# A change to a kernel

A Trainium2 kernel in raw Bass. Each change is traced through the code before it is run; then its result is given, and at the end why.

## The inputs

From the reference program:

~~~python
D_MODEL = 1024
BATCH = 1
SEQ = 1024
DEPTH = 2
DEC_BATCH = 8
DEC_SEQ = 8
PAST_LEN = 8192
PAGE_SIZE = 128
GLA_HEADS = 4
GLA_DK = 32
GLA_DV = 64
GLA_WIDTH = GLA_HEADS * GLA_DV
GLA_LOWRANK = 16
GLA_GATE_TAU = 16.0
GLA_CHUNK = 32
LRU_WIDTH = 256
LRU_BLOCKS = 4
LRU_BLOCK_W = LRU_WIDTH // LRU_BLOCKS
CONV_WIDTH = 4
LRU_C = 8.0
MLA_HEADS = 8
MLA_NOPE = 64
MLA_ROPE = 32
MLA_V = 64
MLA_WIDTH = MLA_HEADS * MLA_V
MLA_Q_LORA = 256
MLA_KV_LORA = 128
ROPE_THETA = 10000.0
ATTN_Q_BLOCK = 128
MIX_WIDTH = GLA_WIDTH + LRU_WIDTH + MLA_WIDTH
D_FF = -(-8 * D_MODEL // (3 * 256)) * 256
DEEPNORM_ALPHA = (2.0 * DEPTH) ** 0.25
DEEPNORM_BETA = (8.0 * DEPTH) ** -0.25
IN_SIZES = (GLA_HEADS * GLA_DK, GLA_HEADS * GLA_DK, GLA_WIDTH, GLA_WIDTH, GLA_LOWRANK,
            LRU_WIDTH, LRU_WIDTH, MLA_Q_LORA, MLA_KV_LORA, MLA_ROPE)
IN_COLS = sum(IN_SIZES)
kernel_name = 'hybrid_gla_rglru_mla_deepnorm_adaln_step'
~~~

The reference program's inputs, by name, type and shape:

~~~text
x_prompt: float32 [1, 1024, 1024]
x_sample: float32 [8, 8, 1024]
c_prompt: float32 [1, 1024]
c_sample: float32 [8, 1024]
state_gla: float32 [2, 8, 4, 32, 64]
state_lru: float32 [2, 8, 256]
state_conv: float32 [2, 8, 3, 256]
cache_ckv: float32 [2, 640, 128, 128]
cache_krope: float32 [2, 640, 128, 32]
page_table: int32 [8, 64]
ln_in_g: float32 [1024]
ln_in_b: float32 [1024]
w_ada: float32 [2, 1024, 6144]
b_ada: float32 [2, 6144]
w_in: float32 [2, 1024, 1712]
gla_w_gate: float32 [2, 16, 128]
gla_b_gate: float32 [2, 128]
gla_norm_g: float32 [2, 64]
lru_conv_w: float32 [2, 4, 256]
lru_conv_b: float32 [2, 256]
lru_w_a: float32 [2, 4, 64, 64]
lru_b_a: float32 [2, 256]
lru_w_x: float32 [2, 4, 64, 64]
lru_b_x: float32 [2, 256]
lru_lambda: float32 [2, 256]
mla_q_norm_g: float32 [2, 256]
mla_w_uq: float32 [2, 256, 8, 96]
mla_kv_norm_g: float32 [2, 128]
mla_w_uk: float32 [2, 128, 8, 64]
mla_w_uv: float32 [2, 128, 8, 64]
w_out: float32 [2, 1024, 1024]
ln1_g: float32 [2, 1024]
ln1_b: float32 [2, 1024]
ffn_w_gu: float32 [2, 1024, 5632]
ffn_w_down: float32 [2, 2816, 1024]
ln2_g: float32 [2, 1024]
ln2_b: float32 [2, 1024]
~~~

## The kernel

This version passes the check below. Parts that the changes do not touch are left out, as marked.

~~~python
from contextlib import ExitStack
import numpy as np
import concourse.bass as bass
from concourse import mybir
F32 = mybir.dt.float32
BF16 = mybir.dt.bfloat16
F32R = mybir.dt.float32r
I32 = mybir.dt.int32
ALU = mybir.AluOpType
ACT = mybir.ActivationFunctionType
AX = mybir.AxisListType
P = 128
D = 1024
KD = D // P
DEPTH = 2
TP = 1024
SB, ST = 8, 8
TS = SB * ST
T = TP + TS
NBLK = 9
SMP = NBLK - 1
GROUPS = [(0, 384), (384, 384), (768, 320)]
PAST, PAGE = 8192, 128
H_GLA, DK, DV = 4, 32, 64
LOWRANK = 16
TAU = 16.0
GC = 32
# ... lines 28 to 41 left out
CA = 512
CB = LOWRANK + QL + L + ROPE
B_DQ, B_KV, B_KR = LOWRANK, LOWRANK + QL, LOWRANK + QL + L
Q_ADA, Q_LN1G, Q_LN1B, Q_LN2G, Q_LN2B = 0, 48, 56, 64, 72
# ... lines 46 to 52 stand in the diff
    return P if blk < SMP else TS
def constants(n_phys):
# ... lines 55 to 79 left out
    for b in range(NBLK):
        n = rows(b)
        c[:n, C_RT + b * 32:C_RT + b * 32 + HALF] = cos[b * P:b * P + n]
        c[:n, C_RT + b * 32 + HALF:C_RT + b * 32 + 32] = sin[b * P:b * P + n]
    c[64:96, C_RC:C_RC + T] = np.concatenate([cos.T, cos.T])
# ... lines 85 to 90 stand in the diff
def build(nc, a, out, n_phys):
    ctx = ExitStack()
    with ctx:
        base0 = -(-nc.sbuf_base // 64) * 64
        def at(name, off, shape, dt=F32):
            return nc.alloc_sbuf_tensor_at(name, shape, dt, offset=base0 + off)[:]
        o_xt, o_ht, o_c = 0, KD * T * 4, 2 * KD * T * 4
        XT = at("xT", o_xt, [P, KD, T])
        HT = at("hT", o_ht, [P, KD, T])
        CST = at("consts", o_c, [P, C_N])
# ... lines 101 to 104 left out
        CTT = at("cT", o, [P, KD, 9]); o += up(KD * 36)
        ADA = at("adaT", o, [P, 48, 9]); o += up(48 * 36)
        PRM = at("params", o, [P, Q_N]); o += up(Q_N * 4)
# ... lines 108 to 115 left out
        TMPF = at("ffn_sample_tmp", o, [P, 2, TS]); o += up(2 * TS * 4)
# ... lines 117 to 126 left out
        TOKA = at("gv_gg", o, [P, NBLK, CA]); o += up(NBLK * CA * 4)
# ... lines 128 to 130 left out
        end = nc.sbuf_usable_end - base0
# ... lines 132 to 137 left out
        def bank(i, n=1):
            return PSUM[:, i:i + n, :].rearrange("p b x -> p (b x)")
# ... lines 140 to 143 left out
        def sem(name):
            s = held[-1].enter_context(nc.semaphore(name))
            taken.append(s.num)
            return s
# ... lines 148 to 171 left out
        def bc(ap, n):
            return ap.unsqueeze(len(ap.shape)).to_broadcast(list(ap.shape) + [n])
# ... lines 174 to 212 left out
        def ln_back(g_col, b_col, src, name, modulate=None):
# ... lines 214 to 240 left out
                def _(act):
                    ln_rows(None, None, act, src, tr, st, sq, nm, None)
                    act.wait_ge(xd, 1)
                    back(act, 0, lambda o, i, s, b: act.activation(o, i, ACT.Identity, bias=b, scale=s))
                    if modulate is not None:
                        act.wait_ge(ed, len(gg) // 2)
                        act.wait_ge(ea, len(gg) // 2)
                        for c in range(0, KD, 2):
                            modulate_prompt(act, c, *modulate)
# ... lines 250 to 279 left out
        def residual(eng, lk, done, tmp, ps, c, n, gate):
# ... lines 281 to 290 left out
            ins.then_inc(done, 1)
        def three_passes(pe, o, wh, wl, xh, xl, first, last):
            wh, wl, xh, xl = (v.bitcast(F32R) for v in (wh, wl, xh, xl))
# ... lines 294 to 304 stand in the diff
            v = a[name] if name in a else out[name]
# ... lines 306 to 346 stand in the diff
            items = [("T", m, n) for m in range(6) for n in range(3)]
            items += [("A", b, 0) for b in range(NBLK)] + [("B", b, 0) for b in range(NBLK)]
            s_wi, s_p = [sem(f"w_in_{x}_in") for x in "012345AB"], sem("params_in")
            with nc.Block() as block:
                @block.sync
                def _(sp):
                    for m in range(6):
                        sp.dma_start(WT[:, :, m * P:m * P + P], of("w_in_T")[:, :, m * P:m * P + P]).then_inc(s_wi[m], 16)
                    sp.dma_start(WA, of("w_in_A")).then_inc(s_wi[6], 16)
                    sp.dma_start(WB, of("w_in_B")).then_inc(s_wi[7], 16)
                    sp.dma_start(PRM, of("params")).then_inc(s_p, 16)
                    sp.wait_ge(s_p, 16)
                @block.tensor
                def _(pe):
                    for g, (kind, i, n) in enumerate(items):
                        if kind == "T" and n == 0:
# ... lines 363 to 409 left out
                def _(act):
                    read(act, 0)
                @block.vector
                def _(dve):
                    read(dve, 1)
                @block.gpsimd
                def _(pool):
                    pool.memset(LXP[:, :, 0:3], 0.0)
        o = r2
        XC = at("xc", o, [P, 2, T]); o += up(2 * T * 4)
# ... lines 420 to 423 left out
        WLRU = at("w_lru", o, [P, 2, 2, P]); o += up(4 * P * 4)
# ... lines 425 to 431 left out
        def stage_lru():
            s_in, s_st, s_out = sem("lru_weights_in"), sem("conv_state_placed"), sem("lru_stored")
            s_xc, s_g, s_r, s_sp, s_l, s_e = (sem(x) for x in (
# ... lines 435 to 446 stand in the diff
                    sp.wait_ge(s_out, 32)
                @block.gpsimd
                def _(pool):
                    pool.wait_ge(s_in, 48)
# ... lines 451 to 459 left out
                    for c in range(2):
                        pool.wait_ge(s_r, 4 * (c + 1) + 2 * (c + 1))
# ... lines 462 to 478 stand in the diff
                    lk = chain(act, "lru_act")
                    lk(act.activation(SPL[:, 0, :], PRM[:, Q_LAM:Q_LAM + 2], ACT.Abs))
# ... lines 481 to 490 stand in the diff
                        act.wait_ge(s_l, c + 1)
                        act.activation(LA[:, c], LR[:, c], ACT.Exp, scale=-1.0).then_inc(s_e, 1)
                        act.wait_ge(s_e, 2 * c + 1)
                        act.activation(LR[:, c], LR[:, c], ACT.Tanh).then_inc(s_e, 1)
                    for c in range(2):
                        act.wait_ge(s_f, c + 1)
                        act.activation(LF[:, c], LF[:, c], ACT.Sqrt).then_inc(s_sq, 1)
                    act.activation(LG[:, 0], LG[:, 0], ACT.Gelu_apprx_tanh).then_inc(s_ge, 1)
                    act.activation(LG[:, 1], LG[:, 1], ACT.Gelu_apprx_tanh).then_inc(s_ge, 1)
# ... lines 500 to 505 stand in the diff
                    lk(dve.tensor_scalar(SP8, SP8, LRU_C, None, ALU.mult))
# ... lines 507 to 551 left out
        GB = at("log_forget", o, [P, NBLK, P]); o += up(NBLK * P * 4)
        GX = at("gla_tmp", o, [P, NBLK, H_GLA * DV]); o += up(NBLK * 256 * 4)
        OG = at("gla_o", o, [P, NBLK, H_GLA * DV]); o += up(NBLK * 256 * 4)
        EX = at("gla_exps", o, [P, 5, P]); o += up(5 * P * 4)
        EG = at("gla_chunk_decay", o, [P, 2, 8]); o += up(64)
        QB = at("gla_q_blocks", o, [P, H_GLA, P]); o += up(512 * 4)
        KP = at("gla_k_prime", o, [P, P]); o += up(512)
        Q2 = at("gla_q_inter", o, [P, P]); o += up(512)
        K2 = at("gla_k_inter", o, [P, P]); o += up(512)
# ... lines 561 to 563 left out
        UM = at("gla_update", o, [P, 2, 256]); o += up(2048)
        Q2M = at("gla_q_by_seq", o, [P, SB, TS]); o += up(SB * TS * 4)
        K2M = at("gla_k_by_seq", o, [TS, SB, P]); o += up(SB * P * 4)
# ... lines 567 to 571 left out
        assert o <= end, (o, end)
        def stage_gla():
# ... lines 574 to 584 stand in the diff
                    sp.dma_start(WG, of("gla_w_gate")).then_inc(s_in, 16)
                    sp.dma_start(BG, of("gla_b_gate")).then_inc(s_in, 16)
                    sp.dma_start(GN, of("gla_norm_g").partition_broadcast(P)).then_inc(s_in, 16)
                    sp.wait_ge(s_z, 2)
# ... lines 589 to 594 stand in the diff
                        sp.dma_start(of("gla_prompt")[b, :], SR[b, 0, DV * h:DV * h + DV]).then_inc(s_out, 16)
                        sp.dma_start(of("gla_sample")[b], SS0[b, :, DV * h:DV * h + DV]).then_inc(s_out, 16)
                    sp.wait_ge(s_out, 2 * H_GLA * 16)
                @block.gpsimd
                def _(pool):
                    lk = chain(pool, "gla_pool")
                    pool.memset(QB, 0.0).then_inc(s_z, 1)
                    pool.wait_ge(s_z, 1)
                    pool.memset(SS0, 0.0).then_inc(s_z, 1)
                    pool.wait_ge(s_z, 2)
                    lk(pool.memset(SR[:, 0, :], 0.0))
                    lk(pool.memset(GB[TS:P, SMP, :], 0.0))
                    lk(pool.memset(TOKA[TS:P, SMP, :], 0.0))
                    pool.memset(OG[TS:P, SMP, :], 0.0).then_inc(s_z, 1)
# ... lines 609 to 611 left out
                def _(pe):
                    pe.wait_ge(s_in, 48)
                    for blk in range(NBLK):
                        n = rows(blk)
                        if blk >= 2:
                            pe.wait_ge(s_gc, blk - 1)
# ... lines 618 to 624 stand in the diff
                    for blk in range(NBLK):
                        n, nch = rows(blk), chunks(blk)
                        cg, cl = (C_GP, C_LP) if blk < SMP else (C_GS, C_LS)
                        t0 = blk * P
                        if blk:
                            pe.wait_ge(s_f, blk)
                        pe.matmul(bank(0)[:, 0:2 * n + nch], GB[0:n, blk, :], CST[0:n, cg:cg + 2 * n + nch],
# ... lines 632 to 648 stand in the diff
                        for h in range(H_GLA):
# ... lines 650 to 655 stand in the diff
                                b = slice(GC * c, GC * c + GC)
                                ins = pe.matmul(bank(3)[b, 256:512], Q2[:, b], SR[:, c, :], start=False,
                                                stop=True, skip_group_check=True)
                        else:
                            pe.wait_ge(s_k2, 1)
                            for c in range(nch):
                                ins = pe.matmul(bank(3)[0:n, 256:512], Q2M[:, c, :], SS0[:, c, :], start=False,
# ... lines 663 to 680 stand in the diff
                    lk = chain(act, "gla_act")
                    for blk in range(NBLK):
                        n = rows(blk)
                        act.wait_ge(s_gt, blk + 1)
                        act.copy(GLT[:, blk % 2, 0:n], bank(blk % 2)[0:LOWRANK, 0:n]).then_inc(s_gc, 1)
                    act.wait_ge(s_gp, NBLK)
# ... lines 687 to 693 stand in the diff
                    act.activation(GX[:, :, 0:P], GX[:, :, 0:P], ACT.Ln, bias=1.0).then_inc(s_a, 1)
                    for blk in range(NBLK):
                        n, nch = rows(blk), chunks(blk)
# ... lines 697 to 700 left out
                        act.wait_ge(s_cum, blk + 1)
                        act.activation(EX[:, 2, 0:n], bank(0)[:, n:2 * n], ACT.Exp)
                        act.activation(EG[:, blk % 2, 0:nch], bank(0)[:, 2 * n:2 * n + nch], ACT.Exp)
                        act.activation(EX[0:n, 3, :], bank(1)[0:n, 0:P], ACT.Exp).then_inc(s_e, 1)
# ... lines 705 to 710 stand in the diff
                    for c in range(2):
# ... lines 712 to 718 stand in the diff
                    dve.wait_ge(s_a, 1)
# ... lines 720 to 726 stand in the diff
                    dve.wait_ge(s_in, 48)
                    dve.wait_ge(s_si, 64)
                    dve.wait_ge(s_z, 3)
                    for blk in range(NBLK):
                        n, nch = rows(blk), chunks(blk)
# ... lines 732 to 745 left out
                        if blk == SMP:
                            dve.tensor_tensor(Q2M, Q2[:, 0:n].unsqueeze(1).to_broadcast([P, SB, TS]),
                                              CST[:, C_CS:C_CS + 512].rearrange("p (b t) -> p b t", b=SB), ALU.mult)
                            for b in range(SB):
# ... lines 750 to 756 stand in the diff
                                          ALU.mult).then_inc(s_am, 1)
                        if blk < SMP:
                            dve.wait_ge(s_u, blk + 1)
                            if blk:
# ... lines 761 to 767 stand in the diff
                                                               ALU.mult, ALU.add)
                                if c < nch - 1:
                                    lk(ins)
                            ins.then_inc(s_s, 1)
# ... lines 772 to 774 left out
                        dve.tensor_tensor(OG[0:n, blk, :], OG[0:n, blk, :], bank(3)[0:n, 256:512],
                                          ALU.add).then_inc(s_oc, 1)
                        if blk == SMP:
# ... lines 778 to 784 stand in the diff
                    dve.wait_ge(s_oc, NBLK)
                    lk(dve.tensor_tensor(GX, OG, OG, ALU.mult))
                    dve.tensor_reduce(GS, GX.rearrange("p b (h v) -> p (b h) v", h=H_GLA), AX.X,
                                      ALU.add).then_inc(s_n, 1)
                    dve.wait_ge(s_sg, 1)
                    lk(dve.reciprocal(GS, GS))
                    o4 = OG.rearrange("p b (h v) -> p (b h) v", h=H_GLA)
                    lk(dve.tensor_tensor(o4, o4, bc(GS, DV), ALU.mult))
# ... lines 793 to 798 stand in the diff
        CKS = at("ckv_sample", o, [TS, P]); o += up(512)
# ... lines 800 to 1394 left out
                def _(sp):
                    sp.dma_start(WO, of("w_out")).then_inc(s_w, 16)
                @block.tensor
                def _(pe):
                    pe.wait_ge(s_w, 16)
                    for g, (c, n) in enumerate(gg):
                        t0, w = GROUPS[n]
                        if g >= 8:
                            pe.wait_ge(s_ev, g - 7)
                        for k in range(KD):
                            ins = pe.matmul(bank(g % 8)[:, 0:w], WO[:, k, c * P:c * P + P], HT[:, k, t0:t0 + w],
                                            start=(k == 0), stop=(k == KD - 1))
                        ins.then_inc(s_mm, 1)
                @block.vector
                def _(dve):
                    lk = chain(dve, "out_dve")
                    for g, (c, n) in enumerate(gg):
                        dve.wait_ge(s_mm, g + 1)
                        residual(dve, lk, s_ev, TMPR, bank(g % 8), c, n, M_G1)
        PARTS = [(0, 6), (6, 12), (12, 17), (17, NF)]
        NKU = 6
        NSW = 3
        o = r1
        HH = at("h_hi", o, [P, KD, T]); o += up(KD * T * 4)
        HL = at("h_lo", o_ht, [P, KD, T])
        UH = at("ffn_act_hi", o, [P, NKU, T]); o += up(NKU * T * 4)
# ... lines 1421 to 1427 stand in the diff
            s_w = [sem(f"w_ffn_{i}_in") for i in range(NSW)]
# ... lines 1429 to 1435 stand in the diff
                    pieces += [("g", f, f0, KD), ("u", f, f0, KD)]
                pieces += [("d", c, f0, f1 - f0) for c in range(KD)]
# ... lines 1438 to 1440 left out
            seen, number = {"g": 0, "u": 0, "d": 0}, []
# ... lines 1442 to 1445 left out
            with nc.Block() as block:
                @block.sync
                def _(sp):
                    for i, (kind, c, f0, nk) in enumerate(pieces):
                        if i >= NSW:
                            sp.wait_ge(s_mm, 3 * (i - NSW + 1))
                        if kind == "d":
                            src = a["w_down"][bass.ds(layer[0], 1), c, :, f0:f0 + nk]
                        else:
# ... lines 1455 to 1474 stand in the diff
                        for k in range(nk):
                            if g == 0:
# ... lines 1477 to 1493 stand in the diff
                    for g, (i, n) in enumerate(gg):
# ... lines 1495 to 1498 left out
                def _(act):
                    def split(i):
                        nk = pieces[i][3]
                        act.wait_ge(s_w[i % NSW], 16 * (i // NSW + 1))
                        act.copy(WHI[:, i % NSW, 0:nk].bitcast(F32R), WRAW[:, i % NSW, 0:nk]).then_inc(s_wh, 1)
                    def group(g, i, n):
                        kind, f, f0, _ = pieces[i]
                        t0, w = GROUPS[n]
                        if kind == "g":
# ... lines 1508 to 1514 stand in the diff
                                     UT[:, f - f0, t0:t0 + w]).then_inc(s_uh, 1)
                    for k in range(KD):
                        act.copy(HH[:, k].bitcast(F32R), HT[:, k]).then_inc(s_hh, 1)
                    order(split, group)
                @block.vector
                def _(dve):
                    lk = chain(dve, "ffn_dve")
                    def split(i):
                        nk = pieces[i][3]
                        dve.wait_ge(s_wh, i + 1)
                        dve.tensor_tensor(WLO[:, i % NSW, 0:nk].bitcast(F32R), WRAW[:, i % NSW, 0:nk],
                                          WHI[:, i % NSW, 0:nk], ALU.subtract).then_inc(s_wl, 1)
                    def rest(f, f0, n):
# ... lines 1528 to 1532 left out
                    def group(g, i, n):
                        kind, c, f0, _ = pieces[i]
                        t0, w = GROUPS[n]
# ... lines 1536 to 1542 stand in the diff
                            if n == 2:
                                rest(c, f0, 2)
                        elif kind == "d":
                            dve.wait_ge(s_mm, g + 1)
# ... lines 1547 to 1560 stand in the diff
        with nc.Block() as block:
            @block.sync
            def _(sp):
                sp.dma_start(CST, a["consts"]).then_inc(s_c, 16)
                sp.dma_start(CROW, a["c_rows"]).then_inc(s_c, 16)
                sp.dma_start(IBASE, a["idx_base"]).then_inc(s_c, 16)
                sp.dma_start(PT, a["page_of"]).then_inc(s_c, 16)
                sp.dma_start(Z[:, 0:SMP, :], a["x_prompt"].rearrange("(b p) d -> p b d", p=P)).then_inc(s_c, 16)
                sp.dma_start(Z[0:TS, SMP, :], a["x_sample"]).then_inc(s_c, 16)
                sp.dma_start(PRM[:, Q_LN1G:Q_LN1G + 16], a["ln_in"]).then_inc(s_c, 16)
                sp.wait_ge(s_c, 7 * 16)
            @block.scalar
            def _(act):
                act.wait_ge(s_c, 7 * 16)
                act.activation(SROW, CROW, ACT.Silu).then_inc(s_cv, 1)
            @block.tensor
            def _(pe):
                pe.wait_ge(s_cv, 1)
                for c in range(KD):
                    ins = pe.transpose(bank(0)[:, c * 9:c * 9 + 9], SROW[:, c * P:c * P + P],
                                       CST[0:9, C_ID:C_ID + 9])
                ins.then_inc(s_cv, 1)
# ... lines 1583 to 1610 left out
        with nc.Block() as block:
            @block.tensor
            def _(pe):
                for blk in range(NBLK):
                    n = rows(blk)
                    if blk >= 4:
                        pe.wait_ge(s_yc, blk - 3)
                    for c in range(KD):
                        ins = pe.transpose(bank(2 * (blk % 4), 2)[0:n, c * P:c * P + P],
                                           XT[:, c, blk * P:blk * P + n], ident)
                    ins.then_inc(s_y, 1)
            @block.scalar
            def _(act):
                for blk in range(NBLK):
                    n = rows(blk)
                    act.wait_ge(s_y, blk + 1)
                    act.mul(Z[0:n, blk, :], bank(2 * (blk % 4), 2)[0:n, :], 1.0 / ALPHA).then_inc(s_yc, 1)
            @block.sync
            def _(sp):
                for blk in range(NBLK):
                    n = rows(blk)
                    sp.wait_ge(s_yc, blk + 1)
                    dst = out["y_prompt"][blk * P:blk * P + P, :] if blk < SMP else out["y_sample"]
                    sp.dma_start(dst, Z[0:n, blk, :]).then_inc(s_yo, 16)
                sp.wait_ge(s_yo, NBLK * 16)
def kernel(**inputs):
# ... lines 1637 to 1641 left out
    def chunked(v, n):
# ... lines 1643 to 1654 stand in the diff
        for n in range(4):
# ... lines 1656 to 1660 left out
    arrays = {
# ... lines 1662 to 1665 left out
        "x_prompt": x["x_prompt"][0],
# ... lines 1667 to 1673 stand in the diff
        "w_lru": w_lru,
# ... lines 1675 to 1720 left out
~~~

## The check

Each version is built for the chip and then run in the instruction-level simulator with its race detector on. The run must end, and the outputs must be finite and agree with the reference within bounds. A version can fail by a data race, a semaphore race, a deadlock, NaN or inf, wrong values, a read of memory that it has not written, or a refusal by the build. The simulator fills memory that was never written with NaN and refuses most reads of bytes that still belong to an earlier tile. The race detector takes semaphore waits and drains, with what follows from them, as order. Queue order serves between TensorE's matmuls and transposes, except in the row-tile case below; on another engine it does not order a compute instruction's write after an earlier compute instruction's read, whatever the distance. It also counts as data races, when nothing orders them, two engines on one PSUM bank and 32-partition quadrant, reads included; two matmuls from different row tiles of one tiling mode into one bank and quadrant; and two Pool instructions in which different Q7 cores both read or both write the same 16 partitions, the cores being counted from each operand's start partition. A wait on an engine's compute instruction covers its earlier compute instructions. Most reads of SBUF or PSUM bytes last written under another tensor's name are refused, padding included.

## Change 1, to the kernel above

~~~diff
--- before.py
+++ after.py
@@ -46,7 +46,7 @@
 Q_CW, Q_CB, Q_BA, Q_BX, Q_LAM, Q_N = 80, 88, 90, 92, 94, 96
 M_SH1, M_SC1, M_G1, M_SH2, M_SC2, M_G2 = 0, 8, 16, 24, 32, 40
 C_ID, C_GP, C_LP, C_MP, C_GS, C_LS, C_MS, C_BD = 0, 128, 388, 516, 644, 780, 844, 908
-C_CM, C_ONE, C_SM, C_RT, C_RC, C_CS, C_RM, C_N = 1164, 1292, 1420, 1932, 2220, 3308, 3820, 3828
+C_CM, C_ONE, C_SM, C_RT, C_RC, C_CS, C_RM, C_SEL, C_N = 1164, 1292, 1420, 1932, 2220, 3308, 3820, 3828, 3837
 def up(n):
     return -(-n // 32) * 32
 def rows(blk):
@@ -85,6 +85,7 @@
     c[96:128, C_RC:C_RC + T] = np.concatenate([-sin.T, sin.T])
     c[:, C_CS:C_CS + 512] = (np.arange(512)[None, :] // TS == np.arange(512)[None, :] % TS // ST)
     c[:TS, C_RM:C_RM + SB] = ks[:, None] // ST == np.arange(SB)[None, :]
+    c[:, C_SEL:C_SEL + 9] = i[:, None] % 32 == np.arange(9)[None, :]
     half = (i % 2)[:, None]
     base = np.concatenate([half * NCH + np.arange(NCH)[None, :], half], 1).astype(np.float32)
     return c, base
@@ -294,11 +295,11 @@
             pe.matmul(o, wh, xh, start=first, stop=False)
             pe.matmul(o, wh, xl, start=False, stop=False)
             return pe.matmul(o, wl, xh, start=False, stop=last)
-        def ada_vectors(eng, done, ps):
-            eng.tensor_tensor(ADA, ps[:, 0:48 * 9].rearrange("p (m n) -> p m n", n=9),
-                              bc(PRM[:, Q_ADA:Q_ADA + 48], 9), ALU.add).then_inc(done, 1)
+        def ada_vectors(eng, done, ps, n_m):
+            eng.tensor_tensor(ADA[:, 0:n_m], ps[:, 0:n_m * 9].rearrange("p (m n) -> p m n", n=9),
+                              bc(PRM[:, Q_ADA:Q_ADA + n_m], 9), ALU.add).then_inc(done, 1)
             eng.wait_ge(done, 1)
-            for m in (M_SC1, M_SC2):
+            for m in (M_SC1, M_SC2)[0:1 if n_m <= M_SC2 else 2]:
                 eng.tensor_scalar(ADA[:, m:m + 8, :], ADA[:, m:m + 8, :], 1.0, 1.0 / ALPHA, ALU.add,
                                   ALU.mult).then_inc(done, 1)
         def of(name):
@@ -306,41 +307,78 @@
             names = "abcdefg"[:len(v.shape) - 1]
             return v[bass.ds(layer[0], 1)].rearrange(f"o {' '.join(names)} -> (o {names[0]}) {' '.join(names[1:])}")
         layer = [None]
-        NAR = 4
+        NA1 = 4
         o = r1 + up(NBLK * D * 4)
-        WADA = at("w_ada_ring", o, [P, NAR, 4, KD, P])
-        assert o + NAR * 4 * KD * P * 4 <= end
+        WADA = at("w_ada_first", o, [P, NA1, 4, KD, P]); o += NA1 * 4 * KD * P * 4
+        AV1 = at("ada_rows_first", o, [P, NA1, 512]); o += NA1 * 512 * 4
+        assert o <= end
+        def ada_quarter(pe, acc, src, k):
+            j = k % 4
+            return pe.matmul(acc[32 * j:32 * j + 9], CTT[:, k, :], src, start=(k < 4), stop=(k >= 4))
         def stage_ada():
-            s_w = [sem(f"w_ada_{i}_in") for i in range(NAR)]
-            s_p, s_done, s_add = sem("ada_params_in"), sem("ada_piece_done"), sem("ada_ready")
+            s_w = [sem(f"w_ada_{i}_in") for i in range(NA1)]
+            s_p, s_z, s_acc, s_row = sem("ada_params_in"), sem("ada_banks_zero"), sem("ada_rows_in_psum"), sem("ada_rows_kept")
+            s_done, s_add = sem("ada_turned"), sem("ada_ready")
             def load(eng, par):
-                for j in range(par, 12, 2):
-                    if j >= NAR:
-                        eng.wait_ge(s_done, j - NAR + 1)
-                    eng.dma_start(WADA[:, j % NAR], a["w_ada"][DEPTH - 1, 4 * j:4 * j + 4].rearrange(
-                        "m p k n -> p m k n")).then_inc(s_w[j % NAR], 16)
+                for j in range(par, NA1, 2):
+                    eng.dma_start(WADA[:, j], a["w_ada"][DEPTH - 1, 4 * j:4 * j + 4].rearrange(
+                        "m p k n -> p m k n")).then_inc(s_w[j], 16)
             with nc.Block() as block:
                 @block.sync
                 def _(sp):
+                    load(sp, 0)
                     sp.dma_start(PRM[:, Q_ADA:Q_ADA + 48], a["params"][DEPTH - 1, :, Q_ADA:Q_ADA + 48]).then_inc(s_p, 16)
-                    load(sp, 0)
                 @block.scalar
                 def _(act):
                     load(act, 1)
+                    for j in range(NA1):
+                        act.wait_ge(s_acc, j + 1)
+                        act.copy(AV1[:, j], bank(j)).then_inc(s_row, 1)
                 @block.tensor
                 def _(pe):
-                    for j in range(12):
-                        pe.wait_ge(s_w[j % NAR], 16 * (j // NAR + 1))
+                    pe.wait_ge(s_z, 1)
+                    for j in range(NA1):
+                        pe.wait_ge(s_w[j], 16)
+                        for k in range(KD):
+                            ins = ada_quarter(pe, bank(j).rearrange("p (m n) -> p m n", m=4), WADA[:, j, :, k, :], k)
+                        ins.then_inc(s_acc, 1)
+                    for j in range(NA1):
+                        pe.wait_ge(s_row, j + 1)
                         for m in range(4 * j, 4 * j + 4):
-                            for k in range(KD):
-                                ins = pe.matmul(bank(0)[:, m * 9:m * 9 + 9], WADA[:, j % NAR, m % 4, k, :],
-                                                CTT[:, k, :], start=(k == 0), stop=(k == KD - 1))
-                        ins.then_inc(s_done, 1)
+                            ins = pe.matmul(bank(4)[:, m * 9:m * 9 + 9], AV1[:, j, (m % 4) * P:(m % 4) * P + P],
+                                            CST[:, C_SEL:C_SEL + 9], start=True, stop=True)
+                    ins.then_inc(s_done, 1)
                 @block.vector
                 def _(dve):
+                    dve.memset(bank(0, NA1), 0.0).then_inc(s_z, 1)
                     dve.wait_ge(s_p, 16)
-                    dve.wait_ge(s_done, 12)
-                    ada_vectors(dve, s_add, bank(0))
+                    dve.wait_ge(s_done, 1)
+                    ada_vectors(dve, s_add, bank(4), 4 * NA1)
+        WAN = at("w_ada_pair", o_ht + 4 * T * 4, [P, 2, 2, KD, P])
+        AEV = at("ada_rows", end - 1024, [P, 256])
+        ADA_LRU, ADA_PAIRS = 6, 24
+        def ada_load(eng, pairs, s_aw, s_aa):
+            for q, p in enumerate(pairs):
+                if q >= 2:
+                    eng.wait_ge(s_aa, q - 1)
+                eng.dma_start(WAN[:, q % 2], of("w_ada")[2 * p:2 * p + 2].rearrange(
+                    "m p k n -> p m k n")).then_inc(s_aw[q % 2], 16)
+        def ada_turn(pe, p):
+            for m in (2 * p, 2 * p + 1):
+                ins = pe.matmul(bank(7)[:, m * 9:m * 9 + 9], AEV[:, (m % 2) * P:(m % 2) * P + P],
+                                CST[:, C_SEL:C_SEL + 9], start=True, stop=True)
+            return ins
+        def ada_pair(pe, pairs, q, s_aw, s_ac, s_aa):
+            if q:
+                pe.wait_ge(s_ac, q)
+                ada_turn(pe, pairs[q - 1])
+            pe.wait_ge(s_aw[q % 2], 16 * (q // 2 + 1))
+            for k in range(KD):
+                ins = ada_quarter(pe, bank(6)[:, 0:256].rearrange("p (m n) -> p m n", m=2), WAN[:, q % 2, :, k, :], k)
+            ins.then_inc(s_aa, 1)
+        def ada_keep(act, q, s_aa, s_ac):
+            act.wait_ge(s_aa, q + 1)
+            act.copy(AEV, bank(6)[:, 0:256]).then_inc(s_ac, 1)
         def stage_in():
             s_mm = sem("in_group_done")
             s_ev = (sem("in_read_act"), sem("in_read_dve"))
@@ -435,12 +473,16 @@
                 "xc_ready", "lru_gate_in_psum", "lru_sigmoid_done", "softplus_done", "decay_log", "decay_exp"))
             s_f, s_sq, s_ix, s_h, s_ge, s_hn = (sem(x) for x in (
                 "lru_factor", "lru_root", "lru_ix", "lru_h", "lru_gelu", "lru_last"))
+            s_aw = [sem("w_ada_pair_0_in"), sem("w_ada_pair_1_in")]
+            s_az, s_aa, s_ac, s_at = sem("ada_bank_zero"), sem("ada_rows_in_psum"), sem("ada_rows_kept"), sem("ada_turned")
+            pairs = range(0, ADA_LRU)
             with nc.Block() as block:
                 @block.sync
                 def _(sp):
                     sp.dma_start(WLRU, of("w_lru")).then_inc(s_in, 16)
                     sp.dma_start(CVS, of("conv_state")).then_inc(s_in, 16)
                     sp.dma_start(H0, of("lru_state")).then_inc(s_in, 16)
+                    ada_load(sp, pairs, s_aw, s_aa)
                     sp.wait_ge(s_hn, 2)
                     sp.dma_start(of("conv_out"), CVO).then_inc(s_out, 16)
                     sp.dma_start(of("lru_out"), HN).then_inc(s_out, 16)
@@ -462,17 +504,22 @@
                         pool.tensor_tensor(LI[:, c], LI[:, c], XC[:, c], ALU.mult).then_inc(s_ix, 1)
                 @block.tensor
                 def _(pe):
-                    pe.wait_ge(s_in, 48)
+                    pe.wait_ge(s_az, 1)
                     g = 0
                     for c in range(2):
+                        for q in range(c * ADA_LRU // 2, (c + 1) * ADA_LRU // 2):
+                            ada_pair(pe, pairs, q, s_aw, s_ac, s_aa)
+                        pe.wait_ge(s_in, 48)
                         pe.wait_ge(s_xc, c + 1)
                         for w in range(2):
                             for t0, n in GROUPS:
-                                if g >= 8:
-                                    pe.wait_ge(s_r, g - 7)
-                                pe.matmul(bank(g % 8)[:, 0:n], WLRU[:, w, c, :], XC[:, c, t0:t0 + n],
+                                if g >= 6:
+                                    pe.wait_ge(s_r, g - 5)
+                                pe.matmul(bank(g % 6)[:, 0:n], WLRU[:, w, c, :], XC[:, c, t0:t0 + n],
                                           start=True, stop=True).then_inc(s_g, 1)
                                 g += 1
+                    pe.wait_ge(s_ac, ADA_LRU)
+                    ada_turn(pe, pairs[-1]).then_inc(s_at, 1)
                 @block.scalar
                 def _(act):
                     g = 0
@@ -481,10 +528,12 @@
                     lk(act.activation(SPL[:, 0, :], SPL[:, 0, :], ACT.Exp, scale=-1.0))
                     act.activation(SPL[:, 1, :], SPL[:, 0, :], ACT.Ln, bias=1.0).then_inc(s_sp, 1)
                     for c in range(2):
+                        for q in range(c * ADA_LRU // 2, (c + 1) * ADA_LRU // 2):
+                            ada_keep(act, q, s_aa, s_ac)
                         for dst, b in ((LR, Q_BA), (LI, Q_BX)):
                             for t0, n in GROUPS:
                                 act.wait_ge(s_g, g + 1)
-                                act.activation(dst[:, c, t0:t0 + n], bank(g % 8)[:, 0:n], ACT.Sigmoid,
+                                act.activation(dst[:, c, t0:t0 + n], bank(g % 6)[:, 0:n], ACT.Sigmoid,
                                                bias=PRM[:, b + c:b + c + 1]).then_inc(s_r, 1)
                                 g += 1
                     for c in range(2):
@@ -500,6 +549,7 @@
                 @block.vector
                 def _(dve):
                     lk = chain(dve, "lru_dve")
+                    dve.memset(bank(6), 0.0).then_inc(s_az, 1)
                     dve.wait_ge(s_sp, 1)
                     lk(dve.tensor_scalar(SP8, PRM[:, Q_LAM:Q_LAM + 2], -1.0, 0.0, ALU.mult, ALU.max))
                     lk(dve.tensor_tensor(SP8, SP8, SPL[:, 1, :], ALU.add))
@@ -574,11 +624,15 @@
             s_in, s_si, s_out, s_z = sem("gla_in"), sem("gla_states_in"), sem("gla_stored"), sem("gla_zeroed")
             s_gt, s_gc, s_gp, s_a, s_ab = (sem(x) for x in (
                 "glrT_in_psum", "glrT_copied", "gate_in_psum", "gate_abs_ln", "log_forget_ready"))
-            s_cum, s_cl, s_e, s_f, s_at, s_am, s_o, s_u, s_s = (sem(x) for x in (
+            s_cum, s_cl, s_e, s_f, s_at_, s_am, s_o, s_u, s_s = (sem(x) for x in (
                 "cumulated", "clamped", "gla_exp", "gla_factors", "attn_in_psum", "attn_masked",
                 "gla_o_in_psum", "update_in_psum", "state_ready"))
             s_oc, s_k2, s_n, s_sg, s_og, s_t, s_tc = (sem(x) for x in (
                 "gla_o_copied", "sample_factors", "gla_rms_sum", "gla_silu", "gla_gated", "gla_turned", "gla_turn_read"))
+            s_aw = [sem("w_ada_pair_0_in"), sem("w_ada_pair_1_in")]
+            s_aa, s_ac, s_at, s_av = sem("ada_rows_in_psum"), sem("ada_rows_kept"), sem("ada_turned"), sem("ada_ready")
+            pairs = range(ADA_LRU, ADA_PAIRS)
+            UB = (4, 5, 2)
             with nc.Block() as block:
                 @block.sync
                 def _(sp):
@@ -589,6 +643,7 @@
                     for h in range(H_GLA):
                         sp.dma_start(SS0[DK * h:DK * h + DK, :, DV * h:DV * h + DV],
                                      of("gla_state")[DK * h:DK * h + DK]).then_inc(s_si, 16)
+                    ada_load(sp, pairs, s_aw, s_aa)
                     sp.wait_ge(s_s, SMP + SB)
                     for h in range(H_GLA):
                         b = slice(DK * h, DK * h + DK)
@@ -618,7 +673,7 @@
                         pe.transpose(bank(blk % 2)[0:LOWRANK, 0:n], TOKB[0:n, blk, 0:LOWRANK],
                                      CST[0:n, C_ID:C_ID + n]).then_inc(s_gt, 1)
                         pe.wait_ge(s_gc, blk + 1)
-                        o_ = bank(4 + blk // 4)[0:n, (blk % 4) * P:(blk % 4) * P + P]
+                        o_ = bank(2 + blk // 4)[0:n, (blk % 4) * P:(blk % 4) * P + P]
                         pe.matmul(o_, GLT[:, blk % 2, 0:n], WG, start=True, stop=False)
                         pe.matmul(o_, CST[0:1, C_ONE:C_ONE + n], BG, start=False, stop=True).then_inc(s_gp, 1)
                     pe.wait_ge(s_ab, 1)
@@ -632,17 +687,22 @@
                                   start=True, stop=True)
                         pe.matmul(bank(1)[0:n, 0:P], CST[0:n, cl:cl + n], GB[0:n, blk, :], start=True, stop=True)
                         pe.transpose(bank(1)[0:n, P:2 * P], GKT[:, t0:t0 + n], ident).then_inc(s_cum, 1)
+                        ada_pair(pe, pairs, 2 * blk, s_aw, s_ac, s_aa)
                         pe.wait_ge(s_f, blk + 1)
-                        pe.matmul(bank(2)[0:n, 0:H_GLA * n].rearrange("s (h t) -> s h t", h=H_GLA), KP[:, 0:n],
-                                  QB[:, :, 0:n], start=True, stop=True).then_inc(s_at, 1)
                         if blk:
                             pe.wait_ge(s_s, blk)
+                        def update(c):
+                            b = slice(GC * c, GC * c + GC)
+                            return pe.matmul(bank(4 + c % 2)[:, 256 * (c // 2):256 * (c // 2) + 256], K2[b, :],
+                                             TOKA[b, blk, 0:256], start=True, stop=True)
                         if blk < SMP:
-                            for c in range(nch):
-                                b = slice(GC * c, GC * c + GC)
-                                ins = pe.matmul(bank(4 + c)[:, 0:256], K2[b, :], TOKA[b, blk, 0:256],
-                                                start=True, stop=True)
-                            ins.then_inc(s_u, 1)
+                            update(0)
+                            update(1)
+                        pe.matmul(bank(2)[0:n, 0:H_GLA * n].rearrange("s (h t) -> s h t", h=H_GLA), KP[:, 0:n],
+                                  QB[:, :, 0:n], start=True, stop=True).then_inc(s_at_, 1)
+                        if blk < SMP:
+                            update(2)
+                            update(3).then_inc(s_u, 1)
                         pe.wait_ge(s_am, blk + 1)
                         if blk:
                             pe.wait_ge(s_oc, blk)
@@ -650,6 +710,7 @@
                             pe.matmul(bank(3)[0:n, DV * h:DV * h + DV], AM[0:n, h, 0:n],
                                       TOKA[0:n, blk, DV * h:DV * h + DV], start=(h == 0), stop=True,
                                       skip_group_check=True)
+                        ada_pair(pe, pairs, 2 * blk + 1, s_aw, s_ac, s_aa)
                         if blk < SMP:
                             pe.wait_ge(s_s, blk + 1)
                             for c in range(nch):
@@ -663,18 +724,20 @@
                                                 stop=(c == nch - 1), skip_group_check=True)
                         ins.then_inc(s_o, 1)
                     for c in range(SB):
-                        if c >= 4:
-                            pe.wait_ge(s_s, SMP + 1 + c - 4)
-                        pe.matmul(bank(4 + c % 4)[:, 0:256], K2M[:, c, :], TOKA[0:TS, SMP, 0:256],
+                        if c >= 3:
+                            pe.wait_ge(s_s, SMP + 1 + c - 3)
+                        pe.matmul(bank(UB[c % 3])[:, 0:256], K2M[:, c, :], TOKA[0:TS, SMP, 0:256],
                                   start=True, stop=True).then_inc(s_u, 1)
+                    pe.wait_ge(s_ac, len(pairs))
+                    ada_turn(pe, pairs[-1]).then_inc(s_at, 1)
                     pe.wait_ge(s_og, 1)
                     for c in range(2):
                         for blk in range(NBLK):
                             g = c * NBLK + blk
                             n = rows(blk)
-                            if g >= 8:
-                                pe.wait_ge(s_tc, g - 7)
-                            pe.transpose(bank(g % 8)[:, 0:n], OG[0:n, blk, c * P:c * P + P],
+                            if g >= 6:
+                                pe.wait_ge(s_tc, g - 5)
+                            pe.transpose(bank(g % 6)[:, 0:n], OG[0:n, blk, c * P:c * P + P],
                                          CST[0:n, C_ID:C_ID + n]).then_inc(s_t, 1)
                 @block.scalar
                 def _(act):
@@ -687,7 +750,7 @@
                     act.wait_ge(s_z, 3)
                     for blk in range(NBLK):
                         n = rows(blk)
-                        act.activation(GX[0:n, blk, 0:P], bank(4 + blk // 4)[0:n, (blk % 4) * P:(blk % 4) * P + P],
+                        act.activation(GX[0:n, blk, 0:P], bank(2 + blk // 4)[0:n, (blk % 4) * P:(blk % 4) * P + P],
                                        ACT.Abs)
                     lk(act.copy(GX[TS:P, SMP, 0:P], GB[TS:P, SMP, :]))
                     lk(act.activation(GX[:, :, 0:P], GX[:, :, 0:P], ACT.Exp, scale=-1.0))
@@ -705,6 +768,8 @@
                         act.wait_ge(s_cl, blk + 1)
                         act.activation(EX[:, 1, 0:n], EX[:, 0, 0:n], ACT.Exp, scale=-1.0)
                         act.activation(EX[:, 4, 0:n], EX[:, 0, 0:n], ACT.Exp).then_inc(s_e, 1)
+                        ada_keep(act, 2 * blk, s_aa, s_ac)
+                        ada_keep(act, 2 * blk + 1, s_aa, s_ac)
                     act.wait_ge(s_n, 1)
                     act.activation(GS, GS, ACT.Sqrt, scale=1.0 / DV, bias=EPS[:, 1:2]).then_inc(s_sg, 1)
                     act.activation(TOKA[:, :, 256:512], TOKA[:, :, 256:512], ACT.Silu).then_inc(s_sg, 1)
@@ -712,7 +777,7 @@
                         for blk in range(NBLK):
                             g, n = c * NBLK + blk, rows(blk)
                             act.wait_ge(s_t, g + 1)
-                            act.copy(HT[:, c, blk * P:blk * P + n], bank(g % 8)[:, 0:n]).then_inc(s_tc, 1)
+                            act.copy(HT[:, c, blk * P:blk * P + n], bank(g % 6)[:, 0:n]).then_inc(s_tc, 1)
                 @block.vector
                 def _(dve):
                     lk = chain(dve, "gla_dve")
@@ -720,7 +785,7 @@
                     for blk in range(NBLK):
                         n = rows(blk)
                         ins = dve.scalar_tensor_tensor(
-                            GB[0:n, blk, :], bank(4 + blk // 4)[0:n, (blk % 4) * P:(blk % 4) * P + P], 0.0,
+                            GB[0:n, blk, :], bank(2 + blk // 4)[0:n, (blk % 4) * P:(blk % 4) * P + P], 0.0,
                             GX[0:n, blk, 0:P], ALU.min, ALU.subtract)
                     ins.then_inc(s_ab, 1)
                     dve.wait_ge(s_ab, 1)
@@ -750,7 +815,7 @@
                                 ins = dve.tensor_scalar(K2M[:, b, :], K2[0:TS, :],
                                                         CST[0:TS, C_RM + b:C_RM + b + 1], None, ALU.mult)
                             ins.then_inc(s_k2, 1)
-                        dve.wait_ge(s_at, blk + 1)
+                        dve.wait_ge(s_at_, blk + 1)
                         dve.tensor_tensor(AM[0:n, :, 0:n],
                                           bank(2)[0:n, 0:H_GLA * n].rearrange("s (h t) -> s h t", h=H_GLA),
                                           CST[0:n, cm:cm + n].unsqueeze(1).to_broadcast([n, H_GLA, n]),
@@ -761,7 +826,7 @@
                                 dve.wait_ge(s_o, blk)
                                 lk(dve.tensor_copy(SR[:, 0, :], SR[:, 4, :]))
                             for c in range(nch):
-                                lk(dve.tensor_tensor(UM[:, c % 2, :], bank(4 + c)[:, 0:256],
+                                lk(dve.tensor_tensor(UM[:, c % 2, :], bank(4 + c % 2)[:, 256 * (c // 2):256 * (c // 2) + 256],
                                                      CST[:, C_BD:C_BD + 256], ALU.mult))
                                 ins = dve.scalar_tensor_tensor(SR[:, c + 1, :], SR[:, c, :],
                                                                EG[:, blk % 2, c:c + 1], UM[:, c % 2, :],
@@ -778,7 +843,7 @@
                             lk(dve.tensor_copy(SR[:, 0, :], SR[:, 4, :]))
                             for c in range(nch):
                                 dve.wait_ge(s_u, SMP + c + 1)
-                                lk(dve.tensor_tensor(UM[:, c % 2, :], bank(4 + c % 4)[:, 0:256],
+                                lk(dve.tensor_tensor(UM[:, c % 2, :], bank(UB[c % 3])[:, 0:256],
                                                      CST[:, C_BD:C_BD + 256], ALU.mult))
                                 dve.scalar_tensor_tensor(SS0[:, c, :], SS0[:, c, :], EG[:, blk % 2, c:c + 1],
                                                          UM[:, c % 2, :], ALU.mult, ALU.add).then_inc(s_s, 1)
@@ -793,6 +858,8 @@
                     lk(dve.tensor_tensor(o4, o4, GN.unsqueeze(1).to_broadcast([P, NBLK * H_GLA, DV]), ALU.mult))
                     dve.wait_ge(s_sg, 2)
                     dve.tensor_tensor(OG, OG, TOKA[:, :, 256:512], ALU.mult).then_inc(s_og, 1)
+                    dve.wait_ge(s_at, 1)
+                    ada_vectors(dve, s_av, bank(7), 48)
         o = r1
         QLAT = at("q_latT", o, [P, SB, H, ST]); o += up(TS * H * 4)
         QRB = at("q_rope_blocks", o, [P, SB, 4, H, ST]); o += up(SB * 4 * 64 * 4)
@@ -1421,7 +1488,6 @@
         UT, UL = at("ffn_act", o, [P, NKU, T]), at("ffn_act_lo", o, [P, NKU, T]); o += up(NKU * T * 4)
         WRAW, WLO = at("w_ffn", o, [P, NSW, KD, P]), at("w_ffn_lo", o, [P, NSW, KD, P]); o += up(NSW * KD * P * 4)
         WHI = at("w_ffn_hi", o, [P, NSW, KD, P]); o += up(NSW * KD * P * 4)
-        WAN = at("w_ada_next", o, [P, KD, P]); o += up(KD * P * 4)
         assert o <= end, (o, end)
         SGT = at("silu_tmp", o_small, [P, 3, 384])
         def stage_ffn():
@@ -1429,7 +1495,6 @@
             s_wh, s_wl, s_hh, s_hl = (sem(x) for x in ("w_ffn_rounded", "w_ffn_split", "h_rounded", "h_split"))
             s_mm, s_sl, s_um, s_uh, s_ul, s_dv = (sem(x) for x in (
                 "ffn_group_in_psum", "silu_done", "u_product", "u_rounded", "u_split", "down_added"))
-            s_aw, s_ad, s_ab = sem("w_ada_next_in"), sem("ada_next_piece_done"), sem("ada_next_biased")
             pieces = []
             for f0, f1 in PARTS:
                 for f in range(f0, f1):
@@ -1455,20 +1520,13 @@
                             src = a["w_gu"][bass.ds(layer[0], 1), 2 * c + (kind == "u")]
                         sp.dma_start(WRAW[:, i % NSW, 0:nk], src.rearrange("o p k n -> (o p) k n")).then_inc(
                             s_w[i % NSW], 16)
-                @block.gpsimd
-                def _(pool):
-                    for m in range(48):
-                        if m:
-                            pool.wait_ge(s_ad, m)
-                        pool.dma_start(WAN, a["w_ada"][bass.ds(layer[0], 1), m].rearrange(
-                            "o p k n -> (o p) k n")).then_inc(s_aw, 16)
                 @block.tensor
                 def _(pe):
                     for g, (i, n) in enumerate(gg):
                         kind, c, f0, nk = pieces[i]
                         t0, w = GROUPS[n]
-                        if g >= 7:
-                            pe.wait_ge(*number[g - 7])
+                        if g >= 8:
+                            pe.wait_ge(*number[g - 8])
                         if n == 0:
                             pe.wait_ge(s_wl, i + 1)
                         xh, xl = (UH, UL) if kind == "d" else (HH, HL)
@@ -1477,17 +1535,9 @@
                                 pe.wait_ge(s_hl, k + 1)
                             if kind == "d" and c == 0:
                                 pe.wait_ge(s_ul, 3 * (f0 + k) + n + 1)
-                            ins = three_passes(pe, bank(g % 7)[:, 0:w], WHI[:, i % NSW, k, :], WLO[:, i % NSW, k, :],
+                            ins = three_passes(pe, bank(g % 8)[:, 0:w], WHI[:, i % NSW, k, :], WLO[:, i % NSW, k, :],
                                                xh[:, k, t0:t0 + w], xl[:, k, t0:t0 + w], k == 0, k == nk - 1)
                         ins.then_inc(s_mm, 1)
-                        if n == 2:
-                            m = i - 4
-                            if 0 <= m < 48:
-                                pe.wait_ge(s_aw, 16 * (m + 1))
-                                for k in range(KD):
-                                    ins = pe.matmul(bank(7)[:, m * 9:m * 9 + 9], WAN[:, k, :], CTT[:, k, :],
-                                                    start=(k == 0), stop=(k == KD - 1))
-                                ins.then_inc(s_ad, 1)
                 def order(split, group):
                     split(0)
                     split(1)
@@ -1508,7 +1558,7 @@
                             act.wait_ge(s_mm, g + 1)
                             if f:
                                 act.wait_ge(s_um, 3 * (f - 1) + n + 1)
-                            act.activation(SGT[:, n, 0:w], bank(g % 7)[:, 0:w], ACT.Silu).then_inc(s_sl, 1)
+                            act.activation(SGT[:, n, 0:w], bank(g % 8)[:, 0:w], ACT.Silu).then_inc(s_sl, 1)
                         elif kind == "u":
                             act.wait_ge(s_um, 3 * f + n + 1)
                             act.copy(UH[:, f - f0, t0:t0 + w].bitcast(F32R),
@@ -1536,7 +1586,7 @@
                         if kind == "u":
                             dve.wait_ge(s_mm, g + 1)
                             dve.wait_ge(s_sl, 3 * c + n + 1)
-                            dve.tensor_tensor(UT[:, c - f0, t0:t0 + w], SGT[:, n, 0:w], bank(g % 7)[:, 0:w],
+                            dve.tensor_tensor(UT[:, c - f0, t0:t0 + w], SGT[:, n, 0:w], bank(g % 8)[:, 0:w],
                                               ALU.mult).then_inc(s_um, 1)
                             if n:
                                 rest(c, f0, n - 1)
@@ -1547,14 +1597,11 @@
                             before = number[g][1] - 1 - 24
                             if before >= 0:
                                 dve.wait_ge(s_dv, before + 1)
-                            residual(dve, lk, s_dv, TMPF, bank(g % 7), c, n, M_G2)
+                            residual(dve, lk, s_dv, TMPF, bank(g % 8), c, n, M_G2)
                     for k in range(KD):
                         dve.wait_ge(s_hh, k + 1)
                         dve.tensor_tensor(HL[:, k].bitcast(F32R), HT[:, k], HH[:, k], ALU.subtract).then_inc(s_hl, 1)
                     order(split, group)
-                    dve.wait_ge(s_ad, 48)
-                    dve.wait_ge(s_dv, number[-1][1])
-                    ada_vectors(dve, s_ab, bank(7))
         s_c, s_cv, s_prep = sem("consts_in"), sem("c_vectors"), sem("prepared")
         CROW = at("c_rows", r2, [9, D])
         SROW = at("silu_rows", r2 + D * 4, [9, D])
@@ -1643,12 +1690,15 @@
         return np.moveaxis(v.reshape(*v.shape[:-1], n, P), -1, -2)
     def by_k(w):
         return np.moveaxis(w.reshape(w.shape[0], -1, P, w.shape[-1]), 1, 2)
+    def at_use(v, axis):
+        first, rest = np.split(v, [M_G1], axis)
+        return np.concatenate([np.roll(first, -1, 0), rest], axis)
     w_in = x["w_in"]
     edges = np.cumsum([0, 128, 128, 256, 256, 16, 256, 256, 256, 128, 32])
     gq, gk, gv, gg, glr, lx, lg, dq, dkv, kr = (w_in[..., edges[i]:edges[i + 1]] for i in range(10))
     conv_w = np.moveaxis(chunked(x["lru_conv_w"], 2), 1, -1).reshape(DEPTH, P, 8)
     params = np.concatenate(
-        [np.roll(chunked(x["b_ada"], 48), -1, 0)] + [chunked(x[k], KD) for k in ("ln1_g", "ln1_b", "ln2_g", "ln2_b")]
+        [at_use(chunked(x["b_ada"], 48), 2)] + [chunked(x[k], KD) for k in ("ln1_g", "ln1_b", "ln2_g", "ln2_b")]
         + [conv_w] + [chunked(x[k], 2) for k in ("lru_conv_b", "lru_b_a", "lru_b_x", "lru_lambda")], -1)
     w_lru = np.zeros((DEPTH, P, 2, 2, P), np.float32)
     for i, k in enumerate(("lru_w_a", "lru_w_x")):
@@ -1667,7 +1717,7 @@
         "x_sample": x["x_sample"].reshape(TS, D),
         "ln_in": np.concatenate([chunked(x["ln_in_g"], KD), chunked(x["ln_in_b"], KD)], -1),
         "params": params,
-        "w_ada": np.roll(np.moveaxis(x["w_ada"].reshape(DEPTH, KD, P, 48, P), (3, 2), (1, 2)), -1, 0),
+        "w_ada": at_use(np.moveaxis(x["w_ada"].reshape(DEPTH, KD, P, 48, P), (3, 2), (1, 2)), 1),
         "w_in_T": by_k(np.concatenate([gq, gk, lx, lg], -1)),
         "w_in_A": by_k(np.concatenate([gv, gg], -1)),
         "w_in_B": by_k(np.concatenate([glr, dq, dkv, kr], -1)),
~~~

### Trace

1. Hunks in order.
 - Constants: C_SEL = 3828, C_N = 3837; CST gains nine columns.
 - `ada_vectors` takes `n_m`.
 - `stage_ada`: four 64 KiB-in-all pieces, banks 0-3 as rows, bank 4 for the turn, AV1, semaphores s_z, s_acc, s_row.
 - New helpers: WAN in HT chunks 4 to 7, AEV at `end - 1024`, bank 6 for rows, bank 7 for turned vectors.
 - LRU: pairs 0-5, gate banks mod 6.
 - GLA: pairs 6-23, gate banks 2-4, updates in banks 4 and 5, sample updates in UB, transposes mod 6.
 - FFN: old ada path removed, banks mod 8.
 - Host: `at_use` replaces the roll.

2. Is the quarter product correct? `ada_quarter` writes `acc[32*j:32*j+9]` with lhsT CTT[:, k, :] ([128, 9]) and 512 moving columns, one bank. k=0 starts quadrant 0, k=3 starts quadrant 3, k=4 adds to quadrant 0, k=7 to quadrant 3. The Trainium skill's PSUM page confines the clear to bank and written quadrants, so start at k=1 leaves quadrant 0 alone. All eight have K=128, so no row tiles differ. The sums are whole.

3. Rows 9-31 of each quadrant are copied and multiplied by zeros; are they finite? `dve.memset(bank(0, NA1), 0.0)` precedes `pe.wait_ge(s_z, 1)`, and a matmul leaves inactive partitions' data untouched. C_SEL is `i % 32 == n`, so the turn sums four partitions 32j+n. Output [128, 9] per m in bank 4, each start=True, nothing accumulated across m. Good for m = 0, 7, 15.

4. `stage_ada` order. ACT copies bank j after s_acc j+1; PE turns after s_row j+1; DVE reads bank 4 after s_done 1, on the last turn. ADA[:, 0:16] is made, and `(M_SC1, M_SC2)[0:1]` scales only 8:16 since 16 <= 32. Each s_w[j] gets one DMA of 16. Space: this needs 36864+65536+8192 = 110592 above r1; the passing FFN assert held at least 34816+26112+26112+12288+12288+4096 = 115712 above r1. CST grows by 32 bytes after rounding. It fits.

5. Layers. `at_use` rolls only m 0-15. `a["w_ada"][DEPTH-1, 0:16]` is original layer 0. In layer l, pairs 0-7 give the next layer's SH1 and SC1, and the rest give this layer's G1 to G2. The bias uses the same split. ADA is overwritten at the end of GLA, after stage_in has consumed the modulated HT; G1 is read later in the out residual, G2 in FFN. The values match their use.

6. WAN holds 16384 bytes in HT chunks 4-7 (17408 bytes). GLA writes HT chunks 0 and 1. Load q waits `s_aa >= q-1`: q=2 waits for 1, meaning pair 0; q=17 waits for 16, pair 15. PE waits 16*(q//2+1) on the slot's semaphore, 144 for q=17; one DMA per slot is in flight. No mixing of increments.

7. AEV and bank 6. Pair q waits s_ac q, so bank 6 has been read; the turn of q-1 is issued before pair q's matmuls, and ACT overwrites AEV only after s_aa q+1, which covers that turn. Bank 6 was zeroed under s_az in LRU; printed GLA matmuls use banks 0-5 and 7 otherwise, so the zero rows survive. Bank 7 keeps columns 0:108 from LRU; later start=True clears bits, not data. The stage call order is left out.

8. AEV against the stage tensors at the top of SBUF: the assert for GLA only says `o <= end`, and the start of that region is left out. The total cannot be formed, so this stays a risk.

9. LRU for deadlock. PE does pairs 0-2, then six groups, pairs 3-5, six more. ACT keeps 0-2, reads six groups, keeps 3-5. g=6 waits s_r 1, g=11 waits 6; bank g-6 was read. Pool still waits 6 and 12. Loads precede the s_hn wait on SP and depend only on s_aa. No cycle.

10. GLA, blk 0: cum, pair 0, s_f 1, updates 0 and 1, attention, updates 2 and 3, s_am 1, four head products, pair 1, s_s 1, inter products. ACT's keep 1 needs s_aa 2, whose predecessors are DVE's factors and mask, both fed by s_e already incremented. blk 4: pair 8 waits s_ac 8, given at the end of ACT's trip 3. blk 8: pairs 16 and 17, then s_ac 18. No cycle; s_s blk is given by the previous state update, now awaited before attention too.

11. Row tiles: updates 0 and 2 both write bank 4, from rows 0-31 and 64-95, columns 0:256 and 256:512; updates 1 and 3 share bank 5. Could they overlap? Between the pairs stands the attention product with K=128, which occupies all row groups in another tiling mode. The skill's TensorE page has matmuls start and complete in program order, but its PSUM page still warns of different row tiles in one bank. The full-array product separates the two tiles of the 32-row mode; the detector's treatment of that separation is not printed. Likely ordered, with some doubt.

12. Bank sharing across engines. DVE reads bank 2 after s_at_ while PE writes 4 and 5; it reads 4 and 5 only after s_u, and the next updates wait s_s. Gate reads of banks 2-4 end before s_ab. Sample updates: c=0 bank 4, c=2 bank 2 (mask read closed by s_am 9), c=3 waits s_s 9, c=7 waits 13, the reader of c=4. Final transposes: g=6 waits s_tc 1, g=17 waits 12. DVE's read of bank 7 follows s_at, when PE touches only 0-5.

13. FFN: `number[g-8]` with `g % 8` names the previous reader of the same bank; all printed uses changed together. The removed waits concerned WAN, bank 7 and the ADA rewrite only. HL covers HT in full before its reads.

14. Forecast: no certain fault appears. The riskiest new accesses are updates 0 and 2 in bank 4, closed by the K=128 attention matmul between them; second is AEV's place near the end. A pass is expected, with a race as the main alternative.

Verdict before the run: it passes the check (chance of passing: 75 in 100).

### Result

The version was refused by the build.

~~~text
AssertionError: SBUF tensor ada_rows_81 offset=228344 not aligned to 32
  line 1757, in kernel: build(nc, a, out, n_phys)
  line 358, in build: AEV = at("ada_rows", end - 1024, [P, 256])
  line 97, in at: return nc.alloc_sbuf_tensor_at(name, shape, dt, offset=base0 + off)[:]
~~~

## Trying a fix

The message refuses `ada_rows` at offset 228344 because that is no multiple of 32. The line is `AEV = at("ada_rows", end - 1024, [P, 256])`. Since `end` is `nc.sbuf_usable_end - base0` and `at` adds `base0` back, the usable end is 229368, and 228344 leaves 24 when divided by 32. Change 1 set the address by an end that nothing rounds. A repair needs 1024 aligned bytes free in both stages. Rounding down would align it, but step 8 could not show the top free. HT chunks 4 to 7 hold 4 * 1088 * 4 = 17408 bytes; `WAN` takes 16384, leaving exactly 1024. `base0` is a multiple of 64, and 34816, 17408 and 16384 are multiples of 32. No other printed address is counted from `end`.

~~~diff
--- before.py
+++ after.py
@@ -356,5 +356,5 @@
                     ada_vectors(dve, s_add, bank(4), 4 * NA1)
         WAN = at("w_ada_pair", o_ht + 4 * T * 4, [P, 2, 2, KD, P])
-        AEV = at("ada_rows", end - 1024, [P, 256])
+        AEV = at("ada_rows", o_ht + 4 * T * 4 + 4 * KD * P * 4, [P, 256])
         ADA_LRU, ADA_PAIRS = 6, 24
         def ada_load(eng, pairs, s_aw, s_aa):
~~~

The new offset is aligned, begins where `WAN` ends and stops at the end of HT, so it meets neither `WAN` nor the GLA writes to chunks 0 and 1. It likely shares the free time of chunks 4 to 7, on which `WAN` already rests. The remaining risks are a left-out user of chunk 7's tail, and faults that the build refusal hid, above all the row tiles of updates 0 and 2 in bank 4. A pass is more likely than not. Chance of passing: 74 in 100.

The patched version failed with a data race.

~~~text
PsumBankConflict: PSUM bank conflict (core 0): PE WRITE(psum) and the earlier PE WRITE(psum) both use PSUM bank 4, partitions 0-31, and nothing orders them: the earlier instruction is PE instruction #527 and engine PE is only synchronized with PE instructions through #518. PSUM collision: two Tensor Engine matmuls from different row tiles (stationary operands at SBUF partitions 0 and 64, tiling mode 32x128) write the same PSUM bank quadrant (partitions 0-127 and 0-127) without ordering. The PE array runs different row tiles of one tiling mode concurrently; on trn2 this is NRT error 1004 (PSUM_COLLISION) at 4 or more fp32 columns per matmul and silently wrong sums at 1-2 columns. Order the two with a semaphore wait, or put them on different banks. (neuron-cc's scheduler fences such pairs, in a pass concourse does not run; Tile serializes the accesses to each PSUM bank.)
[cut]
~~~

### A second try, on top of the first

The alignment refusal is gone, and a race that it hid now shows. It is the pair doubted in step 11: two matmuls with stationary operands at partitions 0 and 64, tiling mode 32x128, write bank 4. These are `update(0)` and `update(2)`, because `update` takes `K2[b, :]` from row 32 * c and `bank(4 + c % 2)`. The attention product between them gives no order that the detector takes: PE is synchronized only through #518, and the earlier write is #527. `update(1)` and `update(3)` stand alike in bank 5. Change 1 put two updates into each bank. The repair needs a wait covering both earlier updates. `s_at_` is raised once per block by the attention product after them, so PE can wait for `blk + 1` before `update(2)`; further banks are not free.

~~~diff
--- before.py
+++ after.py
@@ -702,4 +702,5 @@
                                   QB[:, :, 0:n], start=True, stop=True).then_inc(s_at_, 1)
                         if blk < SMP:
+                            pe.wait_ge(s_at_, blk + 1)
                             update(2)
                             update(3).then_inc(s_u, 1)
~~~

A wait on the attention product covers PE's earlier instructions, so updates 0 and 1 are complete before 2 and 3, in banks 4 and 5 alike. The next block's updates already follow `s_s`. The product that raises `s_at_` is issued before the wait and needs nothing after it, so no deadlock arises. The cut message may hide another fault, such as a left-out access to HT's tail, but no other printed pair shares this one. Chance of passing: 83 in 100.

The patched version passed the check.

The run confirms both patches together: the aligned start of `AEV`, and an order between updates that share a bank. The first patch moved `AEV` alone, and its run no longer gave the refusal. That chunks 4 to 7 of HT are free in both stages rests on left-out lines and on the run that passed. The patched version was not run on a chip. The wait cures the race and gives up any overlap of `update(2)` with the attention product. "further banks are not free" is not shown: for banks 0 and 1 it rests on left-out lines.

## Why change 1 failed

The first deciding rule is the build's: the absolute offset of an SBUF tensor placed as `at` places it here must be a multiple of 32. Before the change the printed code used `end` as an upper bound in asserts, where its remainder does no harm, and the printed tensors were placed forward, from sizes rounded by `up` or multiples of 32 already.

The second rule is the check's: two matmuls from different row tiles of one tiling mode may not write one bank and quadrant unordered. Queue order does not serve there, nor does a full-array product between them. The Trainium skill's PSUM page likewise leaves this order to software. Before the change `bank(4 + c)` gave each of a block's four updates its own bank.

On a chip. The build refuses this version, so no program exists and nothing reaches a chip.

The trace in hindsight. Steps 8 and 14 weighed only what `AEV` might overlap. They never asked whether `end - 1024` is a legal start. Of the printed tensors, `AEV` alone is counted back from a limit that nothing rounds, while `WAN`, one line above, starts at `o_ht + 4 * T * 4`.

Step 11 found the right pair and the right warning, and then judged it "Likely ordered" because the K=128 product stands between. The check lists semaphore waits and drains as order and excepts row tiles from queue order, and no wait on a PE instruction after `update(0)` precedes `update(2)`. The patched version supplies that wait. Step 14 repeats the error where it calls the pair "closed by the K=128 attention matmul between them". The space sums in step 4 recount correctly.

To carry over. When a change places a tensor by counting back from a memory limit instead of forward from rounded sizes, check that the absolute start, base included, is a multiple of the allocator's 32 bytes, apart from whether it fits. When a change makes matmuls from different row tiles of one tiling mode write one bank and quadrant, look for a semaphore wait or drain that orders them, whatever other product stands between.
